# A change to a kernel

A Trainium2 kernel in raw Bass. Each change is traced through the code before it is run; then its result is given, and at the end why.

## The inputs

From the reference program:

~~~python
D_MODEL = 1024
BATCH = 1
SEQ = 1024
DEPTH = 1
BLOCK = 128
HEAD_DIM = 64
A_HEADS = 4
A_QK = 32
A_V = 2 * A_QK
B_QHEADS = 4
B_KVHEADS = 2
B_WINDOW = 128
C_PATTERNS = ((128, 1), (512, 4), (2048, 16))
C_HEADS = 4
D_HEADS = 4
D_TOPK_MAX = 256
IDX_HEADS = 8
IDX_DIM = 32
REL_BUCKETS = 32
REL_MAX_DIST = 2048
A_BIAS0 = 0
B_BIAS0 = A_BIAS0 + A_HEADS
C_BIAS0 = B_BIAS0 + B_QHEADS
D_BIAS0 = C_BIAS0 + len(C_PATTERNS) * C_HEADS
N_BIAS_HEADS = D_BIAS0 + D_HEADS
N_BRANCH = 4
BRANCH_WIDTH = 256
N_EXPERTS = 16
N_GROUPS = 4
EXPERTS_PER_GROUP = N_EXPERTS // N_GROUPS
TOP_K = 2
GROUP_SCORE_TOPK = 2
D_FF_EXPERT = 256
MOE_BLOCK = 128
DEEPNORM_ALPHA = (2 * DEPTH) ** 0.25
DEEPNORM_BETA = (8 * DEPTH) ** -0.25
IN_WIDTH = sum(w for _, w in IN_SPLITS)
kernel_name = 'hybrid_gated_four_mixer_deepnorm_moe'
_drawn_inputs = setup_inputs
def setup_inputs(seed: int = 0) -> dict:
    key = jax.random.key(seed)
    ks = jax.random.split(key, 21)
    L, D, E, F = DEPTH, D_MODEL, N_EXPERTS, D_FF_EXPERT
    def nrm(k, shape, s):
        return jax.random.normal(k, shape, jnp.float32) * s
    return {
        'x': nrm(ks[0], (BATCH, SEQ, D), 1.0),
        'c': nrm(ks[1], (BATCH, D), 1.0),
        'rel_table': nrm(ks[2], (REL_BUCKETS, N_BIAS_HEADS), 0.5),
        'w_router': nrm(ks[3], (D, E), D ** -0.5),
        'b_router': nrm(ks[4], (E,), 0.01),
        'w_ada': nrm(ks[5], (L, D, 6 * D), 0.1 * D ** -0.5),
        'b_ada': nrm(ks[6], (L, 6 * D), 0.01),
        'w_in': nrm(ks[7], (L, D, IN_WIDTH), D ** -0.5),
        'a_lambda_q': nrm(ks[8], (L, 2, A_QK), 0.1),
        'a_lambda_k': nrm(ks[9], (L, 2, A_QK), 0.1),
        'a_subln_g': 1.0 + nrm(ks[10], (L, A_V), 0.01),
        'b_sinks': nrm(ks[11], (L, B_QHEADS), 0.5),
        'w_branch': nrm(ks[12], (L, N_BRANCH, BRANCH_WIDTH, D), BRANCH_WIDTH ** -0.5),
        'w_out': nrm(ks[13], (L, D, D), DEEPNORM_BETA * D ** -0.5),
        'ln1_g': 1.0 + nrm(ks[14], (L, D), 0.01),
        'ln1_b': nrm(ks[15], (L, D), 0.01),
        'w_exp_gate': nrm(ks[16], (L, E, D, F), D ** -0.5),
        'w_exp_up': nrm(ks[17], (L, E, D, F), D ** -0.5),
        'w_exp_down': nrm(ks[18], (L, E, F, D), DEEPNORM_BETA * F ** -0.5),
        'ln2_g': 1.0 + nrm(ks[19], (L, D), 0.01),
        'ln2_b': nrm(ks[20], (L, D), 0.01),
    }
def setup_inputs(seed=0):
    import zlib
    import numpy as np
    out = dict(_drawn_inputs(seed))
    spreads = {}
    factors = {'a_subln_g': 7.229, 'b_sinks': 23.08, 'ln2_g': 32.247, 'ln2_b': 33.487}
    for name, (base, spread) in spreads.items():
        noise = np.random.default_rng([zlib.crc32(name.encode()), seed]).standard_normal(out[name].shape)
        drawn = base * np.exp(spread * noise) if base else spread * noise
        out[name] = __import__('jax').numpy.asarray(drawn.astype(out[name].dtype))
    for name, factor in factors.items():
        out[name] = (out[name] * factor).astype(out[name].dtype)
    return out
~~~

## The kernel

This version passes the check below. Parts that the changes do not touch are left out, as marked.

~~~python
import math
from contextlib import ExitStack
import numpy as np
import concourse.bass as bass
from concourse import mybir
F32 = mybir.dt.float32
ALU = mybir.AluOpType
ACT = mybir.ActivationFunctionType
AX = mybir.AxisListType
P = 128
D = 1024
S = 1024
KT = D // P
NT = S // P
HALF = 512
HD = 64
NE = 16
FF = 256
ALPHA = 2.0 ** 0.25
EPS = 1e-5
LAM0 = 0.8 - 0.6 * math.exp(0.0)
TOPK = 256
MASKED = -1.0e30
TAKEN = -3.0e38
LOWEST = -3.4e38
SPLITS = (("a_q", 256), ("a_k", 256), ("a_v", 256), ("b_q", 256), ("b_k", 128), ("b_v", 128),
          ("c_q", 768), ("c_k", 768), ("c_v", 768), ("d_q", 256), ("d_k", 64), ("d_v", 64),
          ("i_q", 256), ("i_k", 32), ("i_w", 8), ("gate", 4096))
COL = {}
for _n, _w in SPLITS:
    COL[_n] = sum(w for _, w in SPLITS[:len(COL)])
IN_WIDTH = sum(w for _, w in SPLITS)
TABLES = (("A", 0, 1024, 1023, 1, 1023), ("B", 4, 256, 255, 1, 127), ("C0", 8, 256, 255, 1, 128),
# ... lines 34 to 38 left out
TAB_W = _o
def table_constants():
    onehot = np.zeros((32, TAB_W), np.float32)
    mask = np.zeros((4, TAB_W), np.float32)
# ... lines 43 to 51 left out
    sel = np.zeros((4, 2, P), np.float32)
    for h in range(4):
        sel[h, h // 2, (h % 2) * 64:(h % 2) * 64 + 64] = 1.0
    blockones = np.zeros((P, P), np.float32)
    blockones[:64, :64] = blockones[64:, 64:] = 1.0 / 64
    tri = np.where(np.arange(P)[None, :] <= np.arange(P)[:, None], 0.0, MASKED).astype(np.float32)
    iota = np.broadcast_to(np.arange(16, dtype=np.float32) - 99.0, (P, 16)).copy()
    return dict(onehot=onehot, tabmask=mask, headsel=sel.reshape(4, 256), blockones=blockones,
                ident=np.eye(P, dtype=np.float32), causal=tri, iota=iota)
N_TAB = sum(-(-(x[2] + P) // HALF) for x in TABLES)
def build(nc, t, out, scratch):
    ctx = ExitStack()
    with ctx:
        def sb(name, shape, dt=F32):
            return ctx.enter_context(nc.sbuf_tensor(name, shape, dt))
        def sem(name):
            return ctx.enter_context(nc.semaphore(name))
        KB = 256
        uT_ = sb("uT", [P, KT, S])
        oT_ = sb("oT", [P, 4, 2, S])
        ring_ = sb("ring", [P, 2, KT * HALF])
        qkv_ = sb("qkv", [P, 32 * KB])
        strips_ = sb("strips", [P, 30 * KB])
        SR = sb("SR", [P, 4, S])
        PT = sb("PT", [P, 2, S])
        isel = sb("isel", [P, 4224])
        ident = sb("ident_sb", [P, P])
# ... lines 79 to 83 left out
        modT = sb("modT", [P, 48])
# ... lines 85 to 97 left out
        stats = sb("stats", [P, 2, 2, 6])
        mv = sb("mv", [P, 2, 2])
        sd = sb("sd", [P, 2])
        uT, oT = uT_, oT_
        ring = [ring_[:, i, :].rearrange("p (k n) -> p k n", k=KT) for i in range(2)]
        qT = qkv_[:, 0:2 * S].rearrange("p (a s) -> p a s", a=2)
        kT = qkv_[:, 2 * S:4 * S].rearrange("p (a s) -> p a s", a=2)
        V = qkv_[:, 4 * S:6 * S].rearrange("p (t n) -> p t n", t=NT)
# ... lines 106 to 109 left out
        yacc = xn
        x1 = oT_[:, :, :, :].rearrange("p a b s -> p (a b) s")
        vT = uT_
# ... lines 113 to 117 left out
        rows = strips_[:, 0:6 * S].rearrange("p (r s) -> p r s", r=6)
        pb = [ctx.enter_context(nc.psum_tensor(f"pb{i}", [P, HALF], F32)) for i in range(2)]
        psS = [ctx.enter_context(nc.psum_tensor(f"psS{i}", [P, S], F32)) for i in range(2)]
        psT = ctx.enter_context(nc.psum_tensor("psT", [P, S], F32))
        HSLOT = SR[:, 0:2, :].rearrange("p a (f s) -> p a f s", f=2)
        SIG = SR[:, 2:4, :].rearrange("p a (b s) -> p (a b) s", b=2)
        route = strips_[:, 6 * S:6 * S + 11 * P].rearrange("p (r t e) -> p r t e", r=11, t=NT)
        small = strips_[:, 6 * S + 11 * P:6 * S + 12 * P]
        pair = [(psT[:, 0:HALF], psT[:, HALF:S]), (pb[0][:], pb[1][:])]
# ... lines 127 to 160 left out
        y_ready, y_taken, x1_ready = sem("y_ready"), sem("y_taken"), sem("x1_ready")
        var_ready, sd_ready = sem("var_ready"), sem("sd_ready")
        logit_ready, logit_max, logit_exp, route_ready = (sem(n) for n in ("logit_ready", "logit_max", "logit_exp", "route_ready"))
        e_in, e_used = [sem("e_in0"), sem("e_in1")], sem("e_used")
        gu_ready, gu_taken, gsig_ready = sem("gu_ready"), sem("gu_taken"), sem("gsig_ready")
        h_ready, h_used = sem("h_ready"), sem("h_used")
        down_ready, down_taken = sem("down_ready"), sem("down_taken")
        fin_ready, out_done = sem("fin_ready"), sem("out_done")
        phase = sem("phase")
        dve_step, act_step = sem("dve_step"), sem("act_step")
        w = t["w_in"][0]
# ... lines 172 to 174 left out
        PROJ = {}
        def branch_chunks(name, q, k, v):
            PROJ[name] = len(chunks)
            chunks.append([(w, q, 256, 0)] + k)
            chunks.append([v])
# ... lines 180 to 187 left out
        ORDER = ("B", "C0", "C1", "C2", "A", "D")
        VCOLS = {"A": 256, "B": 128, "C0": 256, "C1": 256, "C2": 256, "D": 64}
        KCOLS = {"A": 2, "B": 2, "C0": 2, "C1": 2, "C2": 2, "D": 1}
        BASE = {"B": 0, "C0": 32, "C1": 64, "C2": 96, "A": 128, "D": 192}
        N_IDX = 8 * (NT - 2)
# ... lines 193 to 203 left out
        def pt_banks(k0, k1):
            return -(-(k1 - k0) // 4)
# ... lines 206 to 211 left out
        def bias_strip(name, h, n):
            if name in "AD":
                return stripAD[:, h, S - n:S]
            if name == "B":
                return stripB[:, h, 256 - n:256]
            g = int(name[1])
            return stripC[g][:, h, 256 - n:256] if g < 2 else stripC[g][:, h, 0:P]
        def idx_tile(j):
            at = sum((i + 1) * P for i in range(2, j))
            return isel[:, at:at + (j + 1) * P]
        def tile_tokens(ap, name, j):
            if name == "C1":
                return ap.rearrange("p (a r) -> p r a", r=4)[:, j // 2, (j % 2) * P:(j % 2) * P + P]
            if name == "C2":
                return ap.rearrange("p (a r) -> p r a", r=8)[:, j, :]
            return ap[:, j * P:(j + 1) * P]
        def half_in_order(dst, src, name, hf):
            if name in ("C1", "C2"):
                r = 4 if name == "C1" else 8
                n = HALF // r
                return (dst.rearrange("p (r a) -> p r a", r=r)[:, :, hf * n:(hf + 1) * n],
                        src.rearrange("p (a r) -> p r a", r=r))
            return dst[:, hf * HALF:(hf + 1) * HALF], src
        def rows_to_tokens(dst, src, name, hf):
            if name in ("C1", "C2"):
                r = 4 if name == "C1" else 8
                return (dst.rearrange("p (a r) -> p r a", r=r)[:, hf * r // 2:(hf + 1) * r // 2, :],
                        src.rearrange("p (r a) -> p r a", r=r // 2))
            return dst[:, hf * HALF:(hf + 1) * HALF], src
        RAW = {"A": 0, "B": 1, "C0": 2, "C1": 0, "C2": 3, "D": 3}
        def stand(eng, n):
            eng.drain().then_inc(phase, 1)
            eng.wait_ge(phase, 5 * n)
        onehot = SR[0:32, :, :].rearrange("p r s -> p (r s)")[:, 0:TAB_W]
        relt = PT[0:32, 0, 0:24]
        bcols = SR[:, 0:2, :].rearrange("p r (c n) -> p (r c n)", n=64)
        fac = [SR[0:4, g, :] for g in range(3)]
        fmax = SR[0:4, 3, :]
        fden = [PT[0:4, 0, :], PT[0:4, 1, :], bm[0:4, 0, :]]
        N_CONST = 15
        def down_w(e):
            return isel[:, (e % 2) * 2 * S:(e % 2 + 1) * 2 * S].rearrange("p (k n) -> p k n", k=2)
        OUTS = {"A": 16 + 6 + NT + 5 * (8 + NT + 32)}
        block = ctx.enter_context(nc.Block())
        @block.sync
        def _(sp):
            for a, b in ((ident[:], t["ident"]), (causal[:], t["causal"]), (bones[:], t["blockones"]),
# ... lines 259 to 267 left out
                         (sink[:], t["b_sinks"][0:1, :].broadcast_to([P, 4]))):
                sp.dma_start(a, b, allow_slow_non_contiguous=True).then_inc(const_in, 16)
            def chunk(n):
                if n >= 2:
                    sp.wait_ge(w_used, n - 1)
                for src, c0, wd, at in chunks[n]:
                    sp.dma_start(ring[n % 2][:, :, at:at + wd],
                                 src[:, c0:c0 + wd].rearrange("(k p) n -> p k n", p=P)).then_inc(w_landed[n % 2], 16)
            chunk(0)
            chunk(1)
# ... lines 278 to 286 left out
            def strip(dst, name, h, s):
                width = {x[0]: x[2] for x in TABLES}[name]
                c0 = TAB_OFF[name] + P - 1
                src = scratch["shifted"][h, 0:P * (TAB_W + P)].rearrange("(p n) -> p n", p=P)[:, c0:c0 + width]
                sp.dma_start(dst, src).then_inc(s, 16)
# ... lines 292 to 296 left out
            for n in range(2, PROJ["D"]):
                chunk(n)
                if n == 13:
                    sp.wait_ge(mod_ready, 1)
                    for r, c0 in ((0, 16), (1, 40)):
                        sp.dma_start(scratch["gates"][r].rearrange("(k p) -> p k", p=P), modT[:, c0:c0 + 8],
                                     allow_slow_non_contiguous=True).then_inc(gcols_out, 16)
            sp.wait_ge(a_biased, 1)
            for h in range(4):
# ... lines 306 to 310 left out
            for r, src in enumerate((scratch["gates"][0:1, :], t["ln1_g"], t["ln1_b"],
                                     scratch["gates"][1:2, :], t["ln2_g"], t["ln2_b"])):
                sp.dma_start(rows[:, r, :], src.broadcast_to([P, D])).then_inc(rows_in, 16)
            for d in range(KT):
                if d >= 2:
# ... lines 316 to 321 left out
                                 t["w_branch"][0, b, :, d * P:(d + 1) * P].rearrange("(k p) n -> p k n", p=P)
                                 ).then_inc(wb_in[d % 2], 16)
            stand(sp, 2)
            for hf in range(2):
                sp.dma_start(ring[hf], t["w_out"][0][:, hf * HALF:(hf + 1) * HALF]
                             .rearrange("(k p) n -> p k n", p=P)).then_inc(wo_in, 16)
            for j in range(NT):
                if j >= 2:
                    sp.wait_ge(x1_ready, j - 1)
                sp.dma_start(SR[:, j % 2, :], t["x"][0, j * P:(j + 1) * P, :]).then_inc(xr_in[j % 2], 16)
            stand(sp, 3)
            sp.dma_start(PT[:, 0, 0:P].rearrange("p (k e) -> p k e", k=KT),
                         t["w_router"].rearrange("(k p) e -> p k e", p=P)).then_inc(router_in, 16)
            sp.dma_start(PT[:, 0, P:P + NE], t["b_router"].rearrange("(a n) -> a n", a=1).broadcast_to([P, NE])
                         ).then_inc(router_in, 16)
            for e in range(NE):
                if e >= 2:
                    sp.wait_ge(e_used, e - 1)
                for at, name in ((0, "w_exp_gate"), (FF, "w_exp_up")):
                    sp.dma_start(ring[e % 2][:, :, at:at + FF],
                                 t[name][0, e].rearrange("(k p) n -> p k n", p=P)).then_inc(e_in[e % 2], 16)
                sp.dma_start(down_w(e), t["w_exp_down"][0, e].rearrange("(k p) n -> p k n", p=P)
                             ).then_inc(e_in[e % 2], 16)
            for j in range(NT):
                sp.wait_ge(fin_ready, j + 1)
                sp.dma_start(out[0, j * P:(j + 1) * P, :], yacc[:, j, :]).then_inc(out_done, 16)
            sp.wait_ge(out_done, 16 * NT)
        @block.tensor
        def _(pe):
            mm = nc.tensor.matmul
# ... lines 352 to 357 left out
            def landed(n):
                pe.wait_ge(w_landed[n % 2], 16 * sum(len(chunks[i]) for i in range(n % 2, n + 1, 2)))
            def bank():
                if n_out >= 2:
                    pe.wait_ge(out_taken, n_out - 1)
                return pb[n_out % 2]
            def norm_bank():
                if n_norm >= 2:
                    pe.wait_ge(norm_taken, n_norm - 1)
                return psT[:, (n_norm % 2) * HALF:(n_norm % 2 + 1) * HALF]
# ... lines 368 to 583 left out
                    last = mm(psT[:, j * NE:(j + 1) * NE], vT[:, k, j * P:(j + 1) * P],
                              PT[:, 0, k * NE:(k + 1) * NE], start=(k == 0), stop=(k == KT - 1))
            last.then_inc(logit_ready, 1)
            n = m = 0
            for e in range(NE):
                pe.wait_ge(e_in[e % 2], 48 * (e // 2 + 1))
                for hf in range(2):
                    for f in range(2):
                        if n >= 2:
                            pe.wait_ge(gu_taken, n - 1)
                        for g in range(2):
                            for k in range(KT):
                                last = mm(psS[n % 2][:, g * HALF:(g + 1) * HALF],
                                          ring[e % 2][:, k, g * FF + f * P:g * FF + (f + 1) * P],
                                          vT[:, k, hf * HALF:(hf + 1) * HALF], start=(k == 0), stop=(k == KT - 1))
                        last.then_inc(gu_ready, 1)
                        n += 1
                if e == 0:
                    pe.wait_ge(route_ready, 1)
                for hf in range(2):
                    pe.wait_ge(h_ready, 4 * e + 2 * hf + 2)
                    for j in range(4 * hf, 4 * hf + 4):
                        if m >= 2:
                            pe.wait_ge(down_taken, m - 1)
                        for c in range(2):
                            for f in range(2):
                                last = mm(pair[m % 2][c], HSLOT[:, hf, f, (j % 4) * P:(j % 4 + 1) * P],
                                          down_w(e)[:, f, c * HALF:(c + 1) * HALF], start=(f == 0), stop=(f == 1))
                        last.then_inc(down_ready, 1)
                        m += 1
                    pe.drain().then_inc(h_used, 1)
                pe.drain().then_inc(e_used, 1)
        @block.scalar
        def _(act):
            fn = nc.scalar.activation
            n_out = n_self = n_pt = n_vT = 0
            def take(dst, src, scale=1.0, bias=None):
                nonlocal n_out
                act.wait_ge(out_ready, n_out + 1)
                if bias is None:
                    ins = fn(dst, src, ACT.Copy, scale=scale)
                else:
                    ins = fn(dst, src, ACT.Identity, scale=scale, bias=bias)
                ins.then_inc(out_taken, 1)
                n_out += 1
            def nxt():
                return pb[n_out % 2]
            act.wait_ge(const_in, 16 * N_CONST)
            fn(cT[:, 1, :], cT[:, 0, :], ACT.Exp, scale=-1.0).then_inc(act_step, 1)
            act.wait_ge(lam_sum, 1)
            fn(lam[:, 0:2], psT[:, HALF:HALF + 2], ACT.Exp).then_inc(lam_exp, 1)
            act.wait_ge(mod_ready, 1)
            for k in range(KT):
                for hf in range(2):
# ... lines 638 to 682 left out
                def take_output(i):
                    h, j, k0, k1 = todo[i]
                    dst = tile_tokens(oT[:, RAW[name], h // 2, :], name, j)
                    take(dst[(h % 2) * 64:(h % 2) * 64 + 64], nxt()[0:64, 0:P])
# ... lines 687 to 712 left out
            def take_vT(j):
                nonlocal n_out
                for hf in range(2):
                    act.wait_ge(out_ready, n_out + 1)
                    for q in range(4):
                        k = 4 * hf + q
                        ins = fn(vT[:, k, j * P:(j + 1) * P], pb[n_out % 2][:, q * P:(q + 1) * P], ACT.Identity,
                                 scale=modT[:, 32 + k:33 + k], bias=modT[:, 24 + k:25 + k])
                    ins.then_inc(out_taken, 1)
                    n_out += 1
            for j in range(NT):
                act.wait_ge(var_ready, j + 1)
                fn(sd[:, 0:1], mv[:, 0, 1:2], ACT.Sqrt, bias=epsc[:]).then_inc(sd_ready, 1)
                if j >= 2:
                    take_vT(j - 2)
            take_vT(NT - 2)
            take_vT(NT - 1)
            stand(act, 3)
            act.wait_ge(logit_max, 1)
            fn(route[:, 0], route[:, 0], ACT.Exp).then_inc(logit_exp, 1)
            for n in range(4 * NE):
                act.wait_ge(gu_ready, n + 1)
                if n >= 2:
                    act.wait_ge(gu_taken, n - 1)
                fn(SIG[:, n % 2, :], psS[n % 2][:, 0:HALF], ACT.Sigmoid).then_inc(gsig_ready, 1)
            for j in range(NT):
                act.wait_ge(var_ready, NT + j + 1)
                fn(sd[:, 0:1], mv[:, 0, 1:2], ACT.Sqrt, bias=epsc[:]).then_inc(sd_ready, 1)
        @block.gpsimd
        def _(pool):
            pool.wait_ge(stripAD_in, 128)
            n = 0
            for j in range(2, NT):
                pool.wait_ge(sel_ready, j - 1)
                for h in range(4):
                    if n >= 2:
                        pool.wait_ge(biased, BASE["D"] + 8 + n - 1)
                    elif n == 0:
                        pool.wait_ge(norm_taken, 4 + 24 + 4)
                        pool.wait_ge(sum_done, 2)
                    wd = (j + 1) * P
                    nc.gpsimd.tensor_tensor(bm[:, n % 2, 0:wd], stripAD[:, h, S - wd:S], idx_tile(j), ALU.add
                                            ).then_inc(bm_ready, 1)
                    n += 1
            stand(pool, 1)
            stand(pool, 2)
            stand(pool, 3)
        @block.vector
        def _(dve):
            v = nc.vector
            n_self = 0
            def step(ins):
                nonlocal n_self
                n_self += 1
                ins.then_inc(dve_step, 1)
                dve.wait_ge(dve_step, n_self)
            v.memset(epsc[:], EPS)
            dve.wait_ge(const_in, 16 * N_CONST)
            v.memset(PT[0:32, 1, 0:P], 1.0)
            v.tensor_tensor(PT[0:32, 1, P:P + 2], lamq[:, 0, :], lamq[:, 1, :], ALU.mult).then_inc(lam_ops, 1)
            dve.wait_ge(act_step, 1)
            step(v.tensor_scalar(cT[:, 1, :], cT[:, 1, :], 1.0, None, ALU.add))
# ... lines 775 to 809 left out
            def top_k(j):
                acc = idx_tile(j)
                for _ in range(TOPK // 8):
                    step(v.max(top8[:], acc))
                    step(v.match_replace(acc, top8[:], acc, TAKEN))
                v.tensor_scalar(acc, acc, TAKEN, MASKED, ALU.not_equal, ALU.mult).then_inc(sel_ready, 1)
            n_norm = n_diff = 0
            def norm_src():
                nonlocal n_norm
                dve.wait_ge(norm_ready, n_norm + 1)
                n_norm += 1
                return psT[:, ((n_norm - 1) % 2) * HALF:((n_norm - 1) % 2 + 1) * HALF]
            TOPS = {"B": (2, 3), "C0": (4,), "C1": (5,), "C2": (6,), "A": (7,), "D": ()}
# ... lines 823 to 939 left out
            def layer_norm(dst, tmp, r, n):
                for hf in range(2):
                    ins = v.bn_stats(stats[:, 0, hf, :], tmp[:, hf * HALF:(hf + 1) * HALF])
                    step(ins)
                step(v.bn_aggr(mv[:, 0, :], stats[:, 0, :, :].rearrange("p a b -> p (a b)")))
                dve.sem_inc(var_ready, 1)
                dve.wait_ge(sd_ready, n + 1)
                step(v.reciprocal(sd[:, 1:2], sd[:, 0:1]))
                step(v.tensor_scalar(dst, tmp, mv[:, 0, 0:1], sd[:, 1:2], ALU.subtract, ALU.mult))
                step(v.tensor_tensor(dst, dst, rows[:, r, :], ALU.mult))
                return v.tensor_tensor(dst, dst, rows[:, r + 1, :], ALU.add)
# ... lines 951 to 963 left out
            R = [route[:, i] for i in range(11)]
# ... lines 965 to 977 left out
            for a in range(4):
                for b in range(a + 1, 4):
# ... lines 980 to 982 left out
                    first = False
            def first_best(mask, vals, n, tmp_):
                iot = iota[:, 0:n].unsqueeze(1).broadcast_to([P, NT, n])
                spread = c1.unsqueeze(2).broadcast_to([P, NT, n])
                step(v.tensor_reduce(c1, vals, AX.X, ALU.max))
                step(v.tensor_tensor(tmp_, vals, spread, ALU.is_equal))
                step(v.tensor_tensor(tmp_, tmp_, iot, ALU.mult))
                step(v.tensor_reduce(c1, tmp_, AX.X, ALU.min))
                step(v.tensor_tensor(mask, iot, spread, ALU.is_equal))
# ... lines 992 to 997 left out
            step(v.tensor_scalar(R[7], R[6], 2.0 * MASKED, None, ALU.mult))
            step(v.tensor_tensor(R[5], R[5], R[7], ALU.add))
            first_best(R[8], R[5], NE, R[4])
            step(v.tensor_tensor(R[6], R[6], R[8], ALU.add))
            step(v.tensor_tensor(R[6], R[6], R[0], ALU.mult))
            step(v.tensor_reduce(c1, R[6], AX.X, ALU.add))
            step(v.reciprocal(c1, c1))
            v.tensor_tensor(R[9], R[6], b3(c1), ALU.mult).then_inc(route_ready, 1)
            dve.wait_ge(route_ready, 1)
            m = 0
            def hidden(n):
                e, hf, f = n // 4, n // 2 % 2, n % 2
                dve.wait_ge(gsig_ready, n + 1)
                dve.wait_ge(gu_ready, n + 1)
                if e >= 1:
                    dve.wait_ge(h_used, 2 * (e - 1) + hf + 1)
                step(v.tensor_tensor(SIG[:, n % 2, :], psS[n % 2][:, 0:HALF], SIG[:, n % 2, :], ALU.mult))
                v.tensor_tensor(HSLOT[:, hf, f, :], psS[n % 2][:, HALF:S], SIG[:, n % 2, :], ALU.mult).then_inc(gu_taken, 1)
                dve.wait_ge(gu_taken, n + 1)
                dve.sem_inc(h_ready, 1)
            for e in range(NE):
                for n in range(4 * e, 4 * e + 4):
                    hidden(n)
                for j in range(NT):
                    dve.wait_ge(down_ready, m + 1)
                    for c in range(2):
                        y = yacc[:, j, c * HALF:(c + 1) * HALF]
                        if e == 0:
                            ins = v.tensor_scalar(y, pair[m % 2][c], R[9][:, j, e:e + 1], None, ALU.mult)
                        else:
                            ins = v.scalar_tensor_tensor(y, pair[m % 2][c], R[9][:, j, e:e + 1], y, ALU.mult, ALU.add)
                    ins.then_inc(down_taken, 1)
                    m += 1
            dve.wait_ge(down_taken, m)
            for j in range(NT):
                step(v.tensor_tensor(yacc[:, j, :], yacc[:, j, :], rows[:, 3, :], ALU.mult))
                step(v.scalar_tensor_tensor(tmp, x1[:, j, :], ALPHA, yacc[:, j, :], ALU.mult, ALU.add))
                layer_norm(yacc[:, j, :], tmp, 4, NT + j).then_inc(fin_ready, 1)
_INS = ['x', 'c', 'rel_table', 'w_router', 'b_router', 'w_ada', 'b_ada', 'w_in', 'a_lambda_q', 'a_lambda_k',
        'a_subln_g', 'b_sinks', 'w_branch', 'w_out', 'ln1_g', 'ln1_b', 'w_exp_gate', 'w_exp_up', 'w_exp_down',
        'ln2_g', 'ln2_b']
def kernel(**inputs):
# ... lines 1040 to 1044 left out
    t = {name: nc.dram_tensor(f"in_{name}", a.shape, mybir.dt.from_np(a.dtype), kind="ExternalInput").ap()
         for name, a in arrays.items()}
    out = nc.dram_tensor("out", (1, S, D), F32, kind="ExternalOutput").ap()
    scratch = {"gtab": nc.dram_tensor("gtab", (4, TAB_W), F32, kind="Internal").ap(),
               "shifted": nc.dram_tensor("shifted", (4, P * (TAB_W + P + 1)), F32, kind="Internal").ap(),
               "gates": nc.dram_tensor("gate_rows", (2, D), F32, kind="Internal").ap()}
    build(nc, t, out, scratch)
    r = run_bass_kernel_spmd(nc, [{f"in_{n}": a for n, a in arrays.items()}], core_ids=[0])
    return r.results[0]["out"]
~~~

## The check

Each version is built for the chip and then run in the instruction-level simulator with its race detector on. The run must end, and the outputs must be finite and agree with the reference within bounds. A version can fail by a data race, a semaphore race, a deadlock, NaN or inf, wrong values, a read of memory that it has not written, or a refusal by the build. The simulator fills memory that was never written with NaN and refuses most reads of bytes that still belong to an earlier tile.

## Change 1, to the kernel above

~~~diff
--- before.py
+++ after.py
@@ -16,6 +16,7 @@
 HD = 64
 NE = 16
 FF = 256
+NB = 2 * S // P + NE - 1
 ALPHA = 2.0 ** 0.25
 EPS = 1e-5
 LAM0 = 0.8 - 0.6 * math.exp(0.0)
@@ -56,7 +57,10 @@
     blockones[:64, :64] = blockones[64:, 64:] = 1.0 / 64
     tri = np.where(np.arange(P)[None, :] <= np.arange(P)[:, None], 0.0, MASKED).astype(np.float32)
     iota = np.broadcast_to(np.arange(16, dtype=np.float32) - 99.0, (P, 16)).copy()
-    return dict(onehot=onehot, tabmask=mask, headsel=sel.reshape(4, 256), blockones=blockones,
+    p = np.arange(P, dtype=np.float32)
+    return dict(before=(p[:, None] < p[None, :]).astype(np.float32), ones=np.ones((P, P), np.float32),
+                iota_row=np.broadcast_to(p, (P, P)).copy(),
+                token_id=(p[:, None] + P * np.arange(NT, dtype=np.float32)[None, :]), onehot=onehot, tabmask=mask, headsel=sel.reshape(4, 256), blockones=blockones,
                 ident=np.eye(P, dtype=np.float32), causal=tri, iota=iota)
 N_TAB = sum(-(-(x[2] + P) // HALF) for x in TABLES)
 def build(nc, t, out, scratch):
@@ -98,6 +102,10 @@
         stats = sb("stats", [P, 2, 2, 6])
         mv = sb("mv", [P, 2, 2])
         sd = sb("sd", [P, 2])
+        slot_idx = sb("slot_idx", [P, NB], mybir.dt.int32)
+        slot_now = sb("slot_now", [P, 2], mybir.dt.int32)
+        block_expert = sb("block_expert", [P, NB], mybir.dt.int32)
+        dest_idx = sb("dest_idx", [P, 2 * NT], mybir.dt.int32)
         uT, oT = uT_, oT_
         ring = [ring_[:, i, :].rearrange("p (k n) -> p k n", k=KT) for i in range(2)]
         qT = qkv_[:, 0:2 * S].rearrange("p (a s) -> p a s", a=2)
@@ -119,8 +127,12 @@
         pb = [ctx.enter_context(nc.psum_tensor(f"pb{i}", [P, HALF], F32)) for i in range(2)]
         psS = [ctx.enter_context(nc.psum_tensor(f"psS{i}", [P, S], F32)) for i in range(2)]
         psT = ctx.enter_context(nc.psum_tensor("psT", [P, S], F32))
-        HSLOT = SR[:, 0:2, :].rearrange("p a (f s) -> p a f s", f=2)
-        SIG = SR[:, 2:4, :].rearrange("p a (b s) -> p (a b) s", b=2)
+        XG, XT, YB = (qkv_[:, 2 * i * S:2 * (i + 1) * S].rearrange("p (r s) -> p r s", r=2) for i in range(3))
+        SIG, HN, HT = (qkv_[:, 6 * S + i * HALF:6 * S + (i + 1) * HALF].rearrange("p (r s) -> p r s", r=2) for i in range(3))
+        before, ones, iota_row = (SR[:, 3, i * P:(i + 1) * P] for i in range(3))
+        token_id = SR[:, 3, 3 * P:3 * P + NT]
+        onehots = SR[:, 0:2, :].rearrange("p r s -> p (r s)")
+        block_hot = SR[:, 2, 0:2 * NT * NB].rearrange("p (c b) -> p c b", b=NB)
         route = strips_[:, 6 * S:6 * S + 11 * P].rearrange("p (r t e) -> p r t e", r=11, t=NT)
         small = strips_[:, 6 * S + 11 * P:6 * S + 12 * P]
         pair = [(psT[:, 0:HALF], psT[:, HALF:S]), (pb[0][:], pb[1][:])]
@@ -161,11 +173,23 @@
         y_ready, y_taken, x1_ready = sem("y_ready"), sem("y_taken"), sem("x1_ready")
         var_ready, sd_ready = sem("var_ready"), sem("sd_ready")
         logit_ready, logit_max, logit_exp, route_ready = (sem(n) for n in ("logit_ready", "logit_max", "logit_exp", "route_ready"))
-        e_in, e_used = [sem("e_in0"), sem("e_in1")], sem("e_used")
-        gu_ready, gu_taken, gsig_ready = sem("gu_ready"), sem("gu_taken"), sem("gsig_ready")
-        h_ready, h_used = sem("h_ready"), sem("h_used")
-        down_ready, down_taken = sem("down_ready"), sem("down_taken")
-        fin_ready, out_done = sem("fin_ready"), sem("out_done")
+        moe_const_in = sem("moe_const_in")
+        counts_in, ranks = sem("counts_in"), sem("ranks")
+        hots_ready, slot_sum = sem("hots_ready"), sem("slot_sum")
+        slots_ready = sem("slots_ready")
+        e_in = [sem("e_in0"), sem("e_in1")]
+        xg_in = [sem("xg_in0"), sem("xg_in1")]
+        x1_out = sem("x1_out")
+        xt_ready, xt_taken = sem("xt_ready"), sem("xt_taken")
+        gu_ready, gsig_ready, h_ready = sem("gu_ready"), sem("gsig_ready"), sem("h_ready")
+        ht_ready, ht_taken = sem("ht_ready"), sem("ht_taken")
+        down_ready, yb_ready = sem("down_ready"), sem("yb_ready")
+        yb_out = [sem("yb_out0"), sem("yb_out1")]
+        pick_in = [sem(f"pick_in{i}") for i in range(4)]
+        y_added = sem("y_added")
+        fin_ready = sem("fin_ready")
+        out_done = [sem("out_done0"), sem("out_done1")]
+        silu_ready, pool_step = sem("silu_ready"), sem("pool_step")
         phase = sem("phase")
         dve_step, act_step = sem("dve_step"), sem("act_step")
         w = t["w_in"][0]
@@ -242,6 +266,14 @@
         def stand(eng, n):
             eng.drain().then_inc(phase, 1)
             eng.wait_ge(phase, 5 * n)
+        picks = qkv_[:, 0:4 * S].rearrange("p (r s) -> p r s", r=4)
+        ytmp = SR[:, 0:2, :]
+        yout = qkv_[:, 4 * S:6 * S].rearrange("p (r s) -> p r s", r=2)
+        picked = strips_[:, 6 * S + 7 * P:6 * S + 8 * P]
+        earlier = PT[:, 1, 0:(NT + 1) * NE]
+        topw, rank, blk, moved = (PT[:, 1, 2 * P + 2 * NT * i:2 * P + 2 * NT * (i + 1)] for i in range(4))
+        blk_sum = PT[:, 1, 3 * P:3 * P + NB]
+        blk_cmp = PT[:, 1, HALF:HALF + NB * NE].rearrange("p (b e) -> p b e", e=NE)
         onehot = SR[0:32, :, :].rearrange("p r s -> p (r s)")[:, 0:TAB_W]
         relt = PT[0:32, 0, 0:24]
         bcols = SR[:, 0:2, :].rearrange("p r (c n) -> p (r c n)", n=64)
@@ -249,8 +281,15 @@
         fmax = SR[0:4, 3, :]
         fden = [PT[0:4, 0, :], PT[0:4, 1, :], bm[0:4, 0, :]]
         N_CONST = 15
-        def down_w(e):
-            return isel[:, (e % 2) * 2 * S:(e % 2 + 1) * 2 * S].rearrange("p (k n) -> p k n", k=2)
+        def down_w(r):
+            return isel[:, r * 2 * S:(r + 1) * 2 * S].rearrange("p (k n) -> p k n", k=2)
+        def blocks(eng, step_of):
+            step_of(0, 0, 0)
+            step_of(1, 1, 1)
+            with eng.Fori(1, NB // 2) as i:
+                step_of(i * 2, 0, 2)
+                step_of(i * 2 + 1, 1, 3)
+            step_of(NB - 1, 0, NB - 1)
         OUTS = {"A": 16 + 6 + NT + 5 * (8 + NT + 32)}
         block = ctx.enter_context(nc.Block())
         @block.sync
@@ -322,30 +361,40 @@
                                  t["w_branch"][0, b, :, d * P:(d + 1) * P].rearrange("(k p) n -> p k n", p=P)
                                  ).then_inc(wb_in[d % 2], 16)
             stand(sp, 2)
+            for dst, name in ((before, "before"), (ones, "ones"), (iota_row, "iota_row"), (token_id, "token_id")):
+                sp.dma_start(dst, t[name]).then_inc(moe_const_in, 16)
             for hf in range(2):
                 sp.dma_start(ring[hf], t["w_out"][0][:, hf * HALF:(hf + 1) * HALF]
                              .rearrange("(k p) n -> p k n", p=P)).then_inc(wo_in, 16)
             for j in range(NT):
                 if j >= 2:
                     sp.wait_ge(x1_ready, j - 1)
+                    sp.dma_start(scratch["x1"][(j - 2) * P:(j - 1) * P, :], x1[:, j - 2, :]).then_inc(x1_out, 16)
                 sp.dma_start(SR[:, j % 2, :], t["x"][0, j * P:(j + 1) * P, :]).then_inc(xr_in[j % 2], 16)
+            for j in (NT - 2, NT - 1):
+                sp.wait_ge(x1_ready, j + 1)
+                sp.dma_start(scratch["x1"][j * P:(j + 1) * P, :], x1[:, j, :]).then_inc(x1_out, 16)
             stand(sp, 3)
             sp.dma_start(PT[:, 0, 0:P].rearrange("p (k e) -> p k e", k=KT),
                          t["w_router"].rearrange("(k p) e -> p k e", p=P)).then_inc(router_in, 16)
             sp.dma_start(PT[:, 0, P:P + NE], t["b_router"].rearrange("(a n) -> a n", a=1).broadcast_to([P, NE])
                          ).then_inc(router_in, 16)
-            for e in range(NE):
-                if e >= 2:
-                    sp.wait_ge(e_used, e - 1)
+            sp.wait_ge(slots_ready, 1)
+            def load_weights(b, r, least):
+                if least >= 2:
+                    sp.wait_ge(down_ready, b - 1)
+                e = sp.value_load(block_expert[0:1, bass.ds(b, 1)], min_val=0, max_val=NE - 1)
                 for at, name in ((0, "w_exp_gate"), (FF, "w_exp_up")):
-                    sp.dma_start(ring[e % 2][:, :, at:at + FF],
-                                 t[name][0, e].rearrange("(k p) n -> p k n", p=P)).then_inc(e_in[e % 2], 16)
-                sp.dma_start(down_w(e), t["w_exp_down"][0, e].rearrange("(k p) n -> p k n", p=P)
-                             ).then_inc(e_in[e % 2], 16)
+                    sp.dma_start(ring[r][:, :, at:at + FF],
+                                 t[name][0, bass.ds(e, 1), :, :].rearrange("e (k p) n -> p (e k) n", p=P)).then_inc(e_in[r], 16)
+                sp.dma_start(down_w(r), t["w_exp_down"][0, bass.ds(e, 1), :, :].rearrange("e (k p) n -> p (e k) n", p=P)
+                             ).then_inc(e_in[r], 16)
+            blocks(sp, load_weights)
             for j in range(NT):
                 sp.wait_ge(fin_ready, j + 1)
-                sp.dma_start(out[0, j * P:(j + 1) * P, :], yacc[:, j, :]).then_inc(out_done, 16)
-            sp.wait_ge(out_done, 16 * NT)
+                sp.dma_start(out[0, j * P:(j + 1) * P, :], yout[:, j % 2, :]).then_inc(out_done[j % 2], 16)
+            for o in out_done:
+                sp.wait_ge(o, 16 * NT // 2)
         @block.tensor
         def _(pe):
             mm = nc.tensor.matmul
@@ -584,35 +633,56 @@
                     last = mm(psT[:, j * NE:(j + 1) * NE], vT[:, k, j * P:(j + 1) * P],
                               PT[:, 0, k * NE:(k + 1) * NE], start=(k == 0), stop=(k == KT - 1))
             last.then_inc(logit_ready, 1)
-            n = m = 0
-            for e in range(NE):
-                pe.wait_ge(e_in[e % 2], 48 * (e // 2 + 1))
-                for hf in range(2):
+            pe.wait_ge(moe_const_in, 64)
+            pe.wait_ge(counts_in, 1)
+            mm(pb[0][:, 0:P], before, picked, start=True, stop=False)
+            mm(pb[0][:, 0:P], ones, earlier[:, 0:P], start=False, stop=True)
+            mm(pb[0][:, P:P + NE], ones, earlier[:, P:P + NE], start=True, stop=True).then_inc(ranks, 1)
+            pe.wait_ge(hots_ready, 1)
+            for c in range(2 * NT):
+                last = mm(pb[1][:, 0:NB], onehots[:, c * P:(c + 1) * P], block_hot[:, c, :],
+                          start=(c == 0), stop=(c == 2 * NT - 1))
+            last.then_inc(slot_sum, 1)
+            pe.wait_ge(slots_ready, 1)
+            def rows_T(b, r, least):
+                pe.wait_ge(xg_in[r], (b // 2 + 1) * 16 if isinstance(b, int) else b * 8 + (16 - 8 * r))
+                if least >= 1:
+                    pe.wait_ge(xt_taken, b)
+                for k in range(KT):
+                    last = nc.tensor.transpose(psT[:, k * P:(k + 1) * P], XG[:, r, k * P:(k + 1) * P], ident[:])
+                last.then_inc(xt_ready, 1)
+            def gate_up(b, r, least):
+                pe.wait_ge(e_in[r], (b // 2 + 1) * 48 if isinstance(b, int) else b * 24 + (48 - 24 * r))
+                pe.wait_ge(xt_taken, b + 1)
+                if least >= 2:
+                    pe.wait_ge(ht_taken, b - 1)
+                for k in range(KT):
+                    last = mm(pb[r][:], XT[:, r, k * P:(k + 1) * P], ring[r][:, k, :], start=(k == 0), stop=(k == KT - 1))
+                last.then_inc(gu_ready, 1)
+            def hidden_T(b, r):
+                pe.wait_ge(h_ready, b + 1)
+                for f in range(2):
+                    last = nc.tensor.transpose(pb[r][:, f * P:(f + 1) * P], HN[:, r, f * P:(f + 1) * P], ident[:])
+                last.then_inc(ht_ready, 1)
+            def down(b, r, least):
+                pe.wait_ge(ht_taken, b + 1)
+                if least >= 2:
+                    pe.wait_ge(yb_ready, b - 1)
+                for c in range(2):
                     for f in range(2):
-                        if n >= 2:
-                            pe.wait_ge(gu_taken, n - 1)
-                        for g in range(2):
-                            for k in range(KT):
-                                last = mm(psS[n % 2][:, g * HALF:(g + 1) * HALF],
-                                          ring[e % 2][:, k, g * FF + f * P:g * FF + (f + 1) * P],
-                                          vT[:, k, hf * HALF:(hf + 1) * HALF], start=(k == 0), stop=(k == KT - 1))
-                        last.then_inc(gu_ready, 1)
-                        n += 1
-                if e == 0:
-                    pe.wait_ge(route_ready, 1)
-                for hf in range(2):
-                    pe.wait_ge(h_ready, 4 * e + 2 * hf + 2)
-                    for j in range(4 * hf, 4 * hf + 4):
-                        if m >= 2:
-                            pe.wait_ge(down_taken, m - 1)
-                        for c in range(2):
-                            for f in range(2):
-                                last = mm(pair[m % 2][c], HSLOT[:, hf, f, (j % 4) * P:(j % 4 + 1) * P],
-                                          down_w(e)[:, f, c * HALF:(c + 1) * HALF], start=(f == 0), stop=(f == 1))
-                        last.then_inc(down_ready, 1)
-                        m += 1
-                    pe.drain().then_inc(h_used, 1)
-                pe.drain().then_inc(e_used, 1)
+                        last = mm(psS[r][:, c * HALF:(c + 1) * HALF], HT[:, r, f * P:(f + 1) * P],
+                                  down_w(r)[:, f, c * HALF:(c + 1) * HALF], start=(f == 0), stop=(f == 1))
+                last.then_inc(down_ready, 1)
+            def pe_block(b, r, least):
+                if least < NB - 1:
+                    rows_T(b + 1, 1 - r, least + 1)
+                gate_up(b, r, least)
+                if least >= 1:
+                    down(b - 1, 1 - r, least - 1)
+                hidden_T(b, r)
+            rows_T(0, 0, 0)
+            blocks(pe, pe_block)
+            down(NB - 1, 0, NB - 1)
         @block.scalar
         def _(act):
             fn = nc.scalar.activation
@@ -730,11 +800,34 @@
             stand(act, 3)
             act.wait_ge(logit_max, 1)
             fn(route[:, 0], route[:, 0], ACT.Exp).then_inc(logit_exp, 1)
-            for n in range(4 * NE):
-                act.wait_ge(gu_ready, n + 1)
-                if n >= 2:
-                    act.wait_ge(gu_taken, n - 1)
-                fn(SIG[:, n % 2, :], psS[n % 2][:, 0:HALF], ACT.Sigmoid).then_inc(gsig_ready, 1)
+            def take_rows(b, r, least):
+                act.wait_ge(xt_ready, b + 1)
+                if least >= 2:
+                    act.wait_ge(gu_ready, b - 1)
+                for k in range(KT):
+                    ins = fn(XT[:, r, k * P:(k + 1) * P], psT[:, k * P:(k + 1) * P], ACT.Identity,
+                             scale=modT[:, 32 + k:33 + k], bias=modT[:, 24 + k:25 + k])
+                ins.then_inc(xt_taken, 1)
+            def store_results(b, r):
+                act.wait_ge(yb_ready, b + 1)
+                act.dma_start(scratch["yb"][bass.ds(b * P, P), :] if not isinstance(b, int) else
+                              scratch["yb"][b * P:(b + 1) * P, :], YB[:, r, :]).then_inc(yb_out[r], 16)
+            def act_block(b, r, least):
+                if least < NB - 1:
+                    take_rows(b + 1, 1 - r, least + 1)
+                act.wait_ge(gu_ready, b + 1)
+                if least >= 2:
+                    act.wait_ge(h_ready, b - 1)
+                fn(SIG[:, r, :], pb[r][:, 0:FF], ACT.Sigmoid).then_inc(gsig_ready, 1)
+                act.wait_ge(ht_ready, b + 1)
+                if least >= 2:
+                    act.wait_ge(down_ready, b - 1)
+                fn(HT[:, r, :], pb[r][:, 0:FF], ACT.Copy).then_inc(ht_taken, 1)
+                if least >= 1:
+                    store_results(b - 1, 1 - r)
+            take_rows(0, 0, 0)
+            blocks(act, act_block)
+            store_results(NB - 1, 0)
             for j in range(NT):
                 act.wait_ge(var_ready, NT + j + 1)
                 fn(sd[:, 0:1], mv[:, 0, 1:2], ACT.Sqrt, bias=epsc[:]).then_inc(sd_ready, 1)
@@ -757,6 +850,27 @@
             stand(pool, 1)
             stand(pool, 2)
             stand(pool, 3)
+            pool.wait_ge(x1_out, 16 * NT)
+            pool.wait_ge(slots_ready, 1)
+            def gather_rows(b, r, least):
+                if least >= 2:
+                    pool.wait_ge(xt_ready, b - 1)
+                idx = slot_idx[:, b:b + 1] if isinstance(b, int) else slot_idx[:, bass.ds(b, 1)]
+                nc.gpsimd.tensor_copy(slot_now[:, r:r + 1], idx).then_inc(pool_step, 1)
+                pool.wait_ge(pool_step, b + 1)
+                nc.gpsimd.indirect_dma_start(XG[:, r, :], None, scratch["x1"],
+                                             bass.IndirectOffsetOnAxis(ap=slot_now[:, r:r + 1], axis=0)
+                                             ).then_inc(xg_in[r], 16)
+            blocks(pool, gather_rows)
+            pool.wait_ge(yb_out[0], 16 * (NB // 2 + 1))
+            pool.wait_ge(yb_out[1], 16 * (NB // 2))
+            for c in range(2 * NT):
+                j, m = c // 2, c % 2
+                if c >= 4:
+                    pool.wait_ge(y_added, c // 2 - 1)
+                nc.gpsimd.indirect_dma_start(picks[:, c % 4, :], None, scratch["yb"],
+                                             bass.IndirectOffsetOnAxis(ap=dest_idx[:, 8 * m + j:8 * m + j + 1], axis=0)
+                                             ).then_inc(pick_in[c % 4], 16)
         @block.vector
         def _(dve):
             v = nc.vector
@@ -998,41 +1112,89 @@
             step(v.tensor_scalar(R[7], R[6], 2.0 * MASKED, None, ALU.mult))
             step(v.tensor_tensor(R[5], R[5], R[7], ALU.add))
             first_best(R[8], R[5], NE, R[4])
-            step(v.tensor_tensor(R[6], R[6], R[8], ALU.add))
-            step(v.tensor_tensor(R[6], R[6], R[0], ALU.mult))
-            step(v.tensor_reduce(c1, R[6], AX.X, ALU.add))
+            for m, mask in ((0, R[6]), (1, R[8])):
+                step(v.tensor_tensor(R[4], mask, R[0], ALU.mult))
+                step(v.tensor_reduce(topw[:, 8 * m:8 * m + 8], R[4], AX.X, ALU.add))
+            step(v.tensor_tensor(c1, topw[:, 0:8], topw[:, 8:16], ALU.add))
             step(v.reciprocal(c1, c1))
-            v.tensor_tensor(R[9], R[6], b3(c1), ALU.mult).then_inc(route_ready, 1)
-            dve.wait_ge(route_ready, 1)
-            m = 0
-            def hidden(n):
-                e, hf, f = n // 4, n // 2 % 2, n % 2
-                dve.wait_ge(gsig_ready, n + 1)
-                dve.wait_ge(gu_ready, n + 1)
-                if e >= 1:
-                    dve.wait_ge(h_used, 2 * (e - 1) + hf + 1)
-                step(v.tensor_tensor(SIG[:, n % 2, :], psS[n % 2][:, 0:HALF], SIG[:, n % 2, :], ALU.mult))
-                v.tensor_tensor(HSLOT[:, hf, f, :], psS[n % 2][:, HALF:S], SIG[:, n % 2, :], ALU.mult).then_inc(gu_taken, 1)
-                dve.wait_ge(gu_taken, n + 1)
-                dve.sem_inc(h_ready, 1)
-            for e in range(NE):
-                for n in range(4 * e, 4 * e + 4):
-                    hidden(n)
-                for j in range(NT):
-                    dve.wait_ge(down_ready, m + 1)
-                    for c in range(2):
-                        y = yacc[:, j, c * HALF:(c + 1) * HALF]
-                        if e == 0:
-                            ins = v.tensor_scalar(y, pair[m % 2][c], R[9][:, j, e:e + 1], None, ALU.mult)
-                        else:
-                            ins = v.scalar_tensor_tensor(y, pair[m % 2][c], R[9][:, j, e:e + 1], y, ALU.mult, ALU.add)
-                    ins.then_inc(down_taken, 1)
-                    m += 1
-            dve.wait_ge(down_taken, m)
+            for m in range(2):
+                step(v.tensor_tensor(topw[:, 8 * m:8 * m + 8], topw[:, 8 * m:8 * m + 8], c1, ALU.mult))
+            step(v.tensor_tensor(R[7], R[6], R[8], ALU.add))
+            step(v.memset(earlier[:, 0:NE], 0.0))
             for j in range(NT):
-                step(v.tensor_tensor(yacc[:, j, :], yacc[:, j, :], rows[:, 3, :], ALU.mult))
-                step(v.scalar_tensor_tensor(tmp, x1[:, j, :], ALPHA, yacc[:, j, :], ALU.mult, ALU.add))
-                layer_norm(yacc[:, j, :], tmp, 4, NT + j).then_inc(fin_ready, 1)
+                ins = v.tensor_tensor(earlier[:, (j + 1) * NE:(j + 2) * NE], earlier[:, j * NE:(j + 1) * NE],
+                                      R[7][:, j, :], ALU.add)
+                if j < NT - 1:
+                    step(ins)
+            ins.then_inc(counts_in, 1)
+            dve.wait_ge(moe_const_in, 64)
+            dve.wait_ge(ranks, 1)
+            step(v.tensor_copy(R[1], pb[0][:, 0:P].rearrange("p (t e) -> p t e", t=NT)))
+            cnt, nblk, bend, tmp16 = (small[:, 16 * i:16 * i + 16] for i in range(1, 5))
+            step(v.tensor_copy(cnt, pb[0][:, P:P + NE]))
+            step(v.tensor_scalar(nblk, cnt, 0.0, None, ALU.is_gt))
+            for m in range(1, NT):
+                step(v.scalar_tensor_tensor(nblk, cnt, float(m * P), nblk, ALU.is_gt, ALU.add))
+            src, dst = nblk, bend
+            step(v.tensor_copy(bend, nblk))
+            for sh in (1, 2, 4, 8):
+                step(v.tensor_copy(tmp16, bend))
+                step(v.tensor_tensor(bend[:, sh:NE], tmp16[:, sh:NE], tmp16[:, 0:NE - sh], ALU.add))
+            step(v.tensor_tensor(blk_cmp, bend.unsqueeze(1).broadcast_to([P, NB, NE]),
+                                 iota_row[:, 0:NB].unsqueeze(2).broadcast_to([P, NB, NE]), ALU.is_le))
+            step(v.tensor_reduce(blk_sum, blk_cmp, AX.X, ALU.add))
+            step(v.tensor_scalar(blk_sum, blk_sum, float(NE - 1), None, ALU.min))
+            step(v.tensor_copy(block_expert[:], blk_sum))
+            step(v.tensor_tensor(tmp16, bend, nblk, ALU.subtract))
+            for m, mask in ((0, R[6]), (1, R[8])):
+                step(v.tensor_tensor(R[4], mask, R[1], ALU.mult))
+                step(v.tensor_reduce(rank[:, 8 * m:8 * m + 8], R[4], AX.X, ALU.add))
+                step(v.tensor_tensor(R[4], mask, tmp16.unsqueeze(1).broadcast_to([P, NT, NE]), ALU.mult))
+                step(v.tensor_reduce(blk[:, 8 * m:8 * m + 8], R[4], AX.X, ALU.add))
+            step(v.tensor_scalar(moved, rank, float(P), None, ALU.is_ge))
+            for m in range(2, NT):
+                step(v.scalar_tensor_tensor(moved, rank, float(m * P), moved, ALU.is_ge, ALU.add))
+            step(v.scalar_tensor_tensor(rank, moved, -float(P), rank, ALU.mult, ALU.add))
+            step(v.tensor_tensor(blk, blk, moved, ALU.add))
+            step(v.scalar_tensor_tensor(moved, blk, float(P), rank, ALU.mult, ALU.add))
+            step(v.tensor_copy(dest_idx[:], moved))
+            for c in range(2 * NT):
+                j = c % NT
+                v.tensor_scalar(onehots[:, c * P:(c + 1) * P], iota_row, rank[:, c:c + 1], None, ALU.is_equal)
+                ins = v.tensor_scalar(block_hot[:, c, :], iota_row[:, 0:NB], blk[:, c:c + 1], token_id[:, j:j + 1],
+                                      ALU.is_equal, ALU.mult)
+            ins.then_inc(hots_ready, 1)
+            dve.wait_ge(slot_sum, 1)
+            v.tensor_copy(slot_idx[:], pb[1][:, 0:NB]).then_inc(slots_ready, 1)
+            def results(b, r, least):
+                dve.wait_ge(down_ready, b + 1)
+                if least >= 2:
+                    dve.wait_ge(yb_out[r], b // 2 * 16 if isinstance(b, int) else b * 8 - 8 * r)
+                v.tensor_copy(YB[:, r, :], psS[r][:]).then_inc(yb_ready, 1)
+            def dve_block(b, r, least):
+                dve.wait_ge(gsig_ready, b + 1)
+                v.tensor_tensor(SIG[:, r, :], pb[r][:, 0:FF], SIG[:, r, :], ALU.mult).then_inc(silu_ready, 1)
+                dve.wait_ge(silu_ready, b + 1)
+                if least >= 2:
+                    dve.wait_ge(ht_ready, b - 1)
+                v.tensor_tensor(HN[:, r, :], pb[r][:, FF:2 * FF], SIG[:, r, :], ALU.mult).then_inc(h_ready, 1)
+                if least >= 1:
+                    results(b - 1, 1 - r, least - 1)
+            blocks(dve, dve_block)
+            results(NB - 1, 0, NB - 1)
+            for j in range(NT):
+                q = (2 * j) % 4
+                y = ytmp[:, j % 2, :]
+                dve.wait_ge(pick_in[q], 16 * (j // 2 + 1))
+                step(v.tensor_scalar(y, picks[:, q, :], topw[:, j:j + 1], None, ALU.mult))
+                dve.wait_ge(pick_in[q + 1], 16 * (j // 2 + 1))
+                v.scalar_tensor_tensor(y, picks[:, q + 1, :], topw[:, 8 + j:9 + j], y, ALU.mult, ALU.add).then_inc(y_added, 1)
+                dve.wait_ge(y_added, j + 1)
+                step(v.tensor_tensor(y, y, rows[:, 3, :], ALU.mult))
+                step(v.scalar_tensor_tensor(y, x1[:, j, :], ALPHA, y, ALU.mult, ALU.add))
+                if j >= 2:
+                    dve.wait_ge(out_done[j % 2], 16 * (j // 2))
+                layer_norm(yout[:, j % 2, :], y, 4, NT + j).then_inc(fin_ready, 1)
 _INS = ['x', 'c', 'rel_table', 'w_router', 'b_router', 'w_ada', 'b_ada', 'w_in', 'a_lambda_q', 'a_lambda_k',
         'a_subln_g', 'b_sinks', 'w_branch', 'w_out', 'ln1_g', 'ln1_b', 'w_exp_gate', 'w_exp_up', 'w_exp_down',
         'ln2_g', 'ln2_b']
@@ -1047,6 +1209,8 @@
     out = nc.dram_tensor("out", (1, S, D), F32, kind="ExternalOutput").ap()
     scratch = {"gtab": nc.dram_tensor("gtab", (4, TAB_W), F32, kind="Internal").ap(),
                "shifted": nc.dram_tensor("shifted", (4, P * (TAB_W + P + 1)), F32, kind="Internal").ap(),
+               "x1": nc.dram_tensor("x1_rows", (S, D), F32, kind="Internal").ap(),
+               "yb": nc.dram_tensor("block_results", (NB * P, D), F32, kind="Internal").ap(),
                "gates": nc.dram_tensor("gate_rows", (2, D), F32, kind="Internal").ap()}
     build(nc, t, out, scratch)
     r = run_bass_kernel_spmd(nc, [{f"in_{n}": a for n, a in arrays.items()}], core_ids=[0])
~~~

### Trace

1. The diff, hunk by hunk.
 - `NB = 2 * S // P + NE - 1` = 16 + 15 = 31, placed after `FF`.
 - New constants `before`, `ones`, `iota_row`, `token_id`.
 - New int32 SBUF tiles `slot_idx`, `slot_now`, `block_expert`, `dest_idx`.
 - New views: XG, XT, YB, SIG, HN, HT over `qkv_`; the MoE constants, `onehots` and `block_hot` over SR; `earlier`, `topw`, `rank`, `blk`, `moved`, `blk_sum`, `blk_cmp` over PT; `picks` and `yout` over `qkv_`; `ytmp` over SR; `picked` over `strips_`.
 - New semaphores and the helper `blocks` with `Fori(1, NB // 2)`.
 - SP stores x1 and loads weights by a register expert index.
 - PE does ranks, slot sums, transposes, gate/up and down; ACT does XT, sigmoid, HT and stores; Pool gathers; DVE does routing, the hidden product and the combine.
 - Two DRAM scratch tensors are added.

2. Sizes. `qkv_` has 32·256 = 8192 columns. XG, XT, YB take 0:6144. SIG, HN, HT are each 512 wide at 6144, 6656, 7168, ending at 7680. `block_hot` needs 16·31 = 496 of 1024 columns. `blk_cmp` needs 496 columns from 512, ending at 1008. `down_w(1)` ends at 4096 of 4224. New SBUF growth is (31 + 2 + 31 + 16)·4 = 320 bytes per partition, small.

3. Are constants loaded into live SR? After `stand(sp, 2)`, SP writes SR row 3 columns 0:392, while the x loads use SR rows 0 and 1. Whether `tmp` lies in SR is in a left-out line (106-117 or 951-963). The first LN's use of SR[:, 2] or row 3 is therefore not visible. The old SIG used SR rows 2:4 only after stand 3, so nothing printed collides.

4. x1 stores. For j ≥ 2 SP waits `x1_ready >= j-1`, then stores `x1[:, j-2, :]`. The last two wait 7 and 8. Pool waits `x1_out >= 16*8`, the full total of all eight DMAs, before gathering. The old final loop read x1 afterwards, so x1 survives.

5. PT. The router occupies PT[:, 0, 0:144]; the new tiles are in PT[:, 1]: `earlier` 0:144, `topw` 256:272, `rank` 272:288, `blk` 288:304, `moved` 304:320, `blk_sum` 384:415, `blk_cmp` 512:1008. These do not overlap.

6. Routing operands. R[6] and R[8] are masks; R[0] is the normalised exp. R[7] is their sum. Does `picked` equal R[7]? `route` starts at 6S with P per row, so R[7] is at 6S+7P: yes. `earlier` row j+1 = row j + R[7][j]; the final add is unstepped and carries `counts_in`. PE waits `counts_in`, and every other add has a completion wait. `c1` shape: the old code used `b3(c1)` and `c1.unsqueeze(2)`, so c1 is [P, NT], matching `topw[:, 0:8]`.

7. Rank matmuls. `out = lhsT.T @ rhs` with `before[k, m] = k < m`: row m counts earlier partitions. Adding `ones` times `earlier[:, 0:128]` adds earlier tiles. The third writes columns 128:144 with start=True in the same bank pb[0]. By the Trainium skill's PSUM page, first_mm clears bits, not data; the first group is already complete, so its data stays. `ranks` rides on the last matmul. Does DVE's prior use of pb[0] matter? The y stage is finished before stand 3.

8. Blocks. `nblk` = sum over m=0..7 of cnt > 128m = ceil(cnt/128) up to 1024. `bend` is the inclusive prefix sum. Each scan step copies then adds: columns 0:sh unchanged, correct. `block_expert[b]` = count of bend ≤ b, capped at 15. Total blocks ≤ 31: 2048 rows over 16 experts gives at most 15 + 16 = 31. `moved` = floor(rank/128); `blk` = start + moved; destination = 128·blk + rank%128. All integers below 2^24.

9. Slot matmul. For choice c, `onehots` chunk [token, slot], `block_hot` [token, block] times token id. Size of `onehots`: 16·128 = 2048 = SR rows 0:2. Output [slot, NB] is the token id; empty slots yield 0, a valid row. The `hots_ready` increment rides on the last DVE instruction, but the 31 prior ones are not stepped. Does a DVE increment cover earlier ones? The skill says VectorE is strict FIFO and that the next op does not start until the pipe empties; the original code uses the same style, as in `lam_ops` and `yacc`. The `onehots` writes are earlier in that queue, so PE's wait covers them. fp32 id products: the skill states no loss for fp32 matmul.

10. SR reuse: `onehots` overwrites x rows 0:2, read before stand 3. `token_id[:, j]` uses j = c % NT, matching 8m+j layout. `dest_idx` same layout: `8*m+j`. Closed.

11. slots_ready reaches 1 with the DVE copy of `slot_idx`. `block_expert` and `dest_idx` were stepped earlier. SP, PE and Pool wait 1.

12. SP weight loop: block 0 and 1 unguarded; is `ring` still read? w_out was consumed before stand 3. b=2 waits `down_ready >= 1`, block 0's down, so ring[0] and `down_w(0)` are free. In-loop i=1..14 gives b=2..29, then b=30. Step argument `least` 2 or 3 satisfies the guards. PE thresholds: r=0, b=2: 2·24+48 = 96 = 48·2, right; r=1, b=3: 72+24 = 96, right. xg: b=2: 32; b=3: 24+8 = 32. For `rows_T(b + 1, 1 - r)` in the loop b+1 remains a register expression of the correct parity.

13. Can two DMAs on one e_in slot mix? Block b+2's loads follow down b, which followed the full 48 count. For xg_in[r], b+2 waits `xt_ready >= b+1`, after the earlier transfer was waited. Closed. Pool's `slot_now[:, r]` for b+2: that wait also shows the earlier gather's completion, so its index read has ended.

14. PE deadlock check. `rows_T(1)` waits `xt_taken >= 1`; ACT issues `take_rows(0)` first. gate_up(0) waits xt_taken 1. ACT block 0 calls take_rows(1), then waits gu_ready 1. PE `hidden_T(0)` waits h_ready from DVE, which waits gsig. Block 1: rows_T(2) waits xt_taken 2; gate_up(1); down(0) waits ht_taken 1; hidden_T(1). ACT's take_rows(2) needs xt_ready 3 and gu_ready 1: met. ACT HT at b=2 needs down_ready 1. `results(0)` runs in DVE block 1 after h_ready 2; down(0) precedes hidden_T(1). Middle b=10: down(9) waits `yb_ready >= 8`; results(7) ran in DVE block 8. Last: down(30) waits yb_ready 29. No cycle.

15. PSUM reuse. gate_up(b+2) in pb[r] waits `ht_taken >= b+1`, after ACT's HT read. HN product reads pb[r][:, 256:512], before h_ready; `hidden_T` writes pb[r][:, 0:256] after h_ready. Does ACT's sigmoid read pb[r] concurrently with DVE? gsig precedes DVE. psT is [P, 1024]: eight transposes, 128 each. The first `rows_T(0)` overwrites logits; slots_ready follows their consumption. Can gate_up(1) overlap pb[0] use? Different bank. Block 0 pb[0] after rank copies, pb[1] after slot copy: slots_ready.

16. SIG reuse: ACT b waits `h_ready >= b-1`, covering block b-2. HN: DVE waits ht_ready b-1. XT: gu_ready b-1. YB: b=2 waits yb_out[0] ≥ 16; b=3 waits 24-8 = 16; b=30 waits 240. Each slot's next store follows that wait. The final counts are 16 even and 15 odd blocks: `NB//2+1` = 16 and 15. Closed.

17. Picks. They overlay XG and XT; Pool waits all stores, after all reads of those rows. c ≥ 4 waits `y_added >= c//2 - 1`: c=4 and 5 wait 1; c=14 waits 6. `pick_in[q]` at j: q=0 for even, 2 for odd, threshold 16(j//2+1), correct. `yout` at 4S:6S overlays YB. Does DVE's first yout write follow the last YB store? It waits picks, which follow yb_out totals. Yes. ACT's final Sqrt waits var_ready in order.

18. yout reuse: j=2 waits out_done[0] 16; j=7 waits 48. SP's final counts are 64 each. `ytmp` uses SR 0:2, after `onehots` were consumed. `rows` 3..5 lie in `strips_` below 6S and survive.

19. Weighing. Gather is per partition row with one int32 index each, 4 KiB rows, and SWDGE owns indirect DMA. The activation form agrees with the old one: Sigmoid, product, up. The riskiest access is the gather reading DRAM `x1`, closed by `pool.wait_ge(x1_out, 16 * NT)`. Residual risk is the unseen `tmp` placement against SR row 3 and register-valued waits in `Fori`. The forecast is a pass.

Verdict before the run: it passes the check (chance of passing: 70 in 100).

### Result

The version failed with a data race.

~~~text
RaceCondition: Single-core race (core 0)
WRITE(qkv) without proper synchronization with prior op READ(qkv) that updates yb_out1 to 16, but this WRITE only waited on yb_out1 >= 0. The prior op is SDMA packets on HWDGE queue of Activation (qActDynamicHW) engines 0,1,2,3,4,5,6,7,8,9,10,11,12,13,14,15 (#1 on engine 0).
Prior Instruction I-7821 : ACT DMACopy out=[dt.float32@block_results_set:R[Activation_tmp_7819][[1024, 128], [1, 1024]], R64[Activation_bcreg1_lo:Activation_bcreg1_hi]] in=[dt.float32@qkv_set+5120:[[8192, 128], [1, 1024]], R64[Activation_bcreg1_lo:Activation_bcreg1_hi]] queue=qActDynamicHW mode=Copy oob_is_err=True cce_op=AluOpType.bypass single_packet=False ant_dge_precooked=True  update:S[yb_out1]+=16
Current Instruction I-11263 : DVE TensorCopy wait:S[down_ready]>=R[DVE_tmp_11251] out=[dt.float32@qkv_set+5120:[[8192, 128], [1, 1024]]] in=[dt.float32@psS1_set:[[1024, 128], [1, 1024]]]  update:S[yb_ready]++1
~~~

## Trying a fix

The message names the DVE copy into `YB[:, 1, :]` (`qkv` column 5120): it overwrites a row that an ACT store may still read, having waited only for `yb_out1 >= 0`. In the loop, `dve_block(i * 2, 0, 2)` calls `results(b - 1, 1 - r, least - 1)`, so `least` is 1 and the `yb_out` wait is never built. That suits block 1 at `i = 1`, but at `i = 2` the same code serves block 3, which must wait for block 1's store, count 16. Step 16 checked that count, not whether the wait exists. `down` loses its `yb_ready` wait on `psS[1]` likewise. The repair here gives the delayed calls a loop minimum of at least 2. Peeling blocks 2 and 3 for PE and DVE does so in one place, without waits for zero.

~~~diff
--- before.py
+++ after.py
@@ -284,10 +284,10 @@
         def down_w(r):
             return isel[:, r * 2 * S:(r + 1) * 2 * S].rearrange("p (k n) -> p k n", k=2)
-        def blocks(eng, step_of):
-            step_of(0, 0, 0)
-            step_of(1, 1, 1)
-            with eng.Fori(1, NB // 2) as i:
-                step_of(i * 2, 0, 2)
-                step_of(i * 2 + 1, 1, 3)
+        def blocks(eng, step_of, peel=1):
+            for b in range(2 * peel):
+                step_of(b, b % 2, b)
+            with eng.Fori(peel, NB // 2) as i:
+                step_of(i * 2, 0, 2 * peel)
+                step_of(i * 2 + 1, 1, 2 * peel + 1)
             step_of(NB - 1, 0, NB - 1)
         OUTS = {"A": 16 + 6 + NT + 5 * (8 + NT + 32)}
@@ -682,5 +682,5 @@
                 hidden_T(b, r)
             rows_T(0, 0, 0)
-            blocks(pe, pe_block)
+            blocks(pe, pe_block, 2)
             down(NB - 1, 0, NB - 1)
         @block.scalar
@@ -1181,5 +1181,5 @@
                 if least >= 1:
                     results(b - 1, 1 - r, least - 1)
-            blocks(dve, dve_block)
+            blocks(dve, dve_block, 2)
             results(NB - 1, 0, NB - 1)
             for j in range(NT):
~~~

The loop on PE and DVE now starts at block 4, so its delayed calls start at block 3 with `least` 3 and build both waits: `yb_out[1] >= 16` and `yb_ready >= 2`. Blocks 0 to 30 still run once each, and the awaited store and copy belong to earlier steps, so no cycle appears. No memory is added. The main risk is a second fault in the gathers or the combine, which the first run may not have reached; a pass is likelier. Chance of passing: 77 in 100.

The patched version passed the check.

The pass confirms that the loop bodies now wait before reusing `YB[:, 1, :]`; the patched version was not run on a chip. The patch cures the fault: blocks 2 and 3 are unrolled on PE and DVE, and the loop emits the missing wait. It gives up the compact body there: two more blocks are emitted per engine. The added `yb_ready` wait in `down` was not tested alone. No other printed lagging call keeps the slip.

## Why change 1 failed

The rule comes from the code: `Fori` emits its body once, so a Python test on `least` is decided once for all trips. Before the change, `for e in range(NE)` unrolled every expert, and a guard such as `if m >= 2` saw the real count.

A chip could be harmed too. The Trainium skill's DMA page makes the full completion semaphore the ordering available; a late store could write block 3's values into block 1's rows.

The trace in hindsight. Step 16 went wrong: "b=3 waits 24-8 = 16" evaluates the threshold without checking that the guard emits it. Step 12 had tested `least` 2 or 3 only for the call without a decrement; carrying 2 − 1 = 1 into the lagging call would have shown the gap.

Step 14 errs likewise: "down(9) waits `yb_ready >= 8`" is false, since the loop's `down` for odd blocks has `least` 1. That reuse is still ordered indirectly: ACT's `store_results(1)` waits for `yb_ready` 2, which block 1's copy raises, before ACT raises `ht_taken` to 4, and `down(3)` waits for that 4. The patched version adds the direct wait.

Step 9 leans on the pipe emptying, but the Trainium skill's VectorE page says this is no data-visibility fence; its conclusion held in the check, but that reason proves less than it claims for the chip. Step 19 left register-valued waits in `Fori` as residual risk without expanding them.

To carry over. When a change puts a body in a runtime loop, evaluate every Python guard with the constant passed at each emitted call, including the decremented ones for a lagging stage, and check that the answer suits every trip, before computing the wait's threshold.
